# A change to a kernel

A Trainium2 kernel in raw Bass. Each change is traced through the code before it is run; then its result is given, and at the end why.

## The inputs

From the reference program:

~~~python
D_MODEL = 2048
BATCH = 1
SEQ = 512
DEPTH = 2
HEAD_DIM = 128
ROPE_DIM = HEAD_DIM // 4
ROPE_THETA = 500000.0
Q_BLOCK = 128
NSA_HEADS = 6
NSA_KV_HEADS = 2
NSA_GROUP = NSA_HEADS // NSA_KV_HEADS
CMP_LEN = 32
CMP_STRIDE = 16
SLC_LEN = 64
SLC_TOPK = 16
WINDOW = 512
FORCE_BONUS = 1.0e4
GDN_HEADS = 6
GDN_CONV = 4
GDN_CHUNK = 64
SB_HEADS = 4
NSA_W = NSA_HEADS * HEAD_DIM
KV_W = NSA_KV_HEADS * HEAD_DIM
GDN_W = GDN_HEADS * HEAD_DIM
SB_W = SB_HEADS * HEAD_DIM
MIX_W = NSA_W + GDN_W + SB_W
IN_SPLITS = (NSA_W, KV_W, KV_W, KV_W, KV_W, KV_W, KV_W, 3 * NSA_HEADS, NSA_W,
             3 * GDN_W, GDN_HEADS, GDN_HEADS, GDN_W,
             SB_W, SB_W, SB_W, SB_W)
IN_COLS = sum(IN_SPLITS)
DEEPNORM_ALPHA = (2 * DEPTH) ** 0.25
DEEPNORM_BETA = (8 * DEPTH) ** -0.25
LN_EPS = 1e-5
RMS_EPS = 1e-6
NEG_INF = -1e30
kernel_name = 'hybrid_nsa_gdn_stickbreak_trunk'
~~~

## The kernel

This version passes the check below. Parts that the changes do not touch are left out, as marked.

~~~python
from contextlib import ExitStack
import numpy as np
import concourse.bass as bass
from concourse import mybir
F32 = mybir.dt.float32
F32R = mybir.dt.float32r
I32 = mybir.dt.int32
ALU = mybir.AluOpType
ACT = mybir.ActivationFunctionType
AX = mybir.AxisListType.X
P = 128
# ... lines 12 to 18 stand in the diff
N_CMP = (SEQ - CMP_LEN) // CMP_STRIDE + 1
SCALE = HD ** -0.5
ALPHA = (2 * DEPTH) ** 0.25
# ... lines 22 to 29 left out
KT = DM // P
TT = SEQ // P
# ... lines 32 to 34 left out
MIX_T = (NSA_W + GDN_W + SB_W) // P
SMALL_HALVES = 4
def mixed(tiles, m_each, m_first=0):
    items, m = [], m_first
    for i, t in enumerate(tiles):
        for half in range(2):
# ... lines 41 to 59 left out
LEVELS = (2, 4, 8, 16, 32)
def layout(has_next):
    group = len(group_items(has_next))
    at, n = {"group": SMALL_HALVES, "group_len": group}, SMALL_HALVES + KVH * group
# ... lines 64 to 84 left out
    SMALL_AT[_name] = (SMALL_W, _w)
    SMALL_W += _w
# ... lines 87 to 108 stand in the diff
    blocks["cmp_mul"] = seen.reshape(P, -1)
    rot = np.zeros((P, 2 * ROPE_HALF))
# ... lines 111 to 119 left out
    at, where = 0, {}
# ... lines 121 to 123 left out
    return np.concatenate([np.asarray(b, np.float32) for b in blocks.values()], 1), where
def build(nc, x, positions, c, b_mod, mod0, small_cols, stream, small, lns, const, out, where, layers=DEPTH):
    x_norm = nc.dram_tensor("x_norm", (TT, P, DM), F32, kind="Internal").ap()
    ctx = ExitStack()
    with ctx:
        def sb(name, shape, dt=F32):
            return ctx.enter_context(nc.sbuf_tensor(name, shape, dt))
        h_hi = sb("h_hi", [P, KT, SEQ], F32R)
        h_lo = sb("h_lo", [P, KT, SEQ], F32R)
        yT = sb("yT", [P, MIX_T, SEQ])
        ring = sb("ring", [P, NS, HALF])
        w_hi = sb("w_hi", [P, 2, HALF], F32R)
        w_lo = sb("w_lo", [P, 2, HALF], F32R)
        acc = sb("acc", [P, DM])
        cst = sb("cst", [P, const.shape[1]])
        rope_cs = sb("rope_cs", [2 * ROPE_HALF, 2, SEQ])
# ... lines 140 to 145 stand in the diff
        modT = sb("modT", [P, 2, KT])
        ident_r = sb("ident_r", [P, P], F32R)
        causal_r = sb("causal_r", [P, P], F32R)
        h_mod = sb("h_mod", [P, 2, KT])
# ... lines 150 to 155 left out
        tiny = sb("tiny", [P, 40])
# ... lines 157 to 161 left out
        def C(name, parts=P):
            at, n = where[name]
            return cst[0:parts, at:at + n]
# ... lines 165 to 169 left out
        taps, gnorm = small_part("taps"), small_part("norm_g")
        ident, ones = C("ident"), C("ones")
# ... lines 172 to 177 left out
        bank = [ctx.enter_context(nc.psum_tensor(f"bank{i}", [P, SEQ], F32)) for i in range(8)]
        PJ, SB_, TB, OB, MB = bank[0:2], bank[2:4], bank[4:6], bank[6], bank[7]
        XT = [bank[4], bank[5], bank[2], bank[3]]
        ODD = [bank[0], bank[1], bank[6], bank[7]]
        def A(i, parts=P):
            return arena[0:parts, i, :]
        def tiles(ap):
# ... lines 185 to 196 stand in the diff
        qT, szq, z_raw, z_tanh = [A(8), A(9)], [A(10), A(11)], A(12), A(13)
        v_raw = [A(14), A(15)]
# ... lines 199 to 202 left out
        semaphores = {}
        def S(name):
# ... lines 205 to 212 stand in the diff
                   "o_used": 8, "rec_vn": 1, "rec_state": 1, "gdn_lv_y": 1, "lb_ready": 1,
                   "sb_exp": 1, "sb_pv": 1}
# ... lines 215 to 218 left out
        def after(name, n):
            return n + CREDITS.get(name, 0)
# ... lines 221 to 223 left out
            S(name)
        block = ctx.enter_context(nc.Block())
# ... lines 226 to 234 stand in the diff
        sb_2_fill = spread(2 * KT, [1] * SB_STEPS)
        sb_3_fill = spread(KT, [1, 1, 1] + [0] * (SB_STEPS - 3))
# ... lines 237 to 260 left out
        def _(sp):
# ... lines 262 to 270 left out
            for l in range(layers):
# ... lines 272 to 278 left out
                def load(first, n):
                    with sp.Fori(0, n // NS) as n4:
                        for i in range(NS):
                            sp.wait_ge(S(f"raw_free{i}"), n4 + ((HALVES_AT[l] + first) // NS + 1))
# ... lines 283 to 287 left out
                if l < layers - 1:
                    sp.wait_ge(S("y_ready"), after("y_ready", l * 16 + NSA_H + GDN_H))
# ... lines 290 to 299 left out
        def _(pe):
            mm, tr = pe.matmul, pe.transpose
            def each_tile(dst, lhs, rhs):
                for t in range(TT):
# ... lines 304 to 313 stand in the diff
                    at = slice(t * P, (t + 1) * P)
                    last = tr(dst[:, at], src[:, at], ident)
                return last
            def column_tile(tile, split, b, k0, k1):
                for k in range(k0, k1):
                    half, i = divmod(k, KT // 2)
                    if k == 0:
                        pe.wait_ge(S("p_copied"), tile)
                    if i == 0 or k == k0:
                        pe.wait_ge(S("split_ready"), split + half + 1)
# ... lines 324 to 342 left out
            for l in range(layers):
# ... lines 344 to 371 left out
                for t in range(TT):
                    last = mm(MB[:, t * 32:t * 32 + N_SMALL], A(16, N_SMALL)[:, t * P:(t + 1) * P],
                              ident[0:N_SMALL, 0:N_SMALL], start=True, stop=True)
                last.then_inc(S("smallT_done"), 1)
# ... lines 376 to 382 stand in the diff
                        column_tile(l * LAYER_TILES + g * GROUP_TILES + tile,
                                    split_of_group(l, g) + 2 * tile, tile % 2, k0, k1)
# ... lines 385 to 430 left out
                    for r in range(GROUP):
                        H = G * GROUP + r
                        q = qT[r % 2]
                        for s in range(NSA_STEPS):
# ... lines 435 to 463 left out
                            if s == 2:
                                pe.wait_ge(S("cmp_pT_ready"), H + 1)
                                pe.wait_ge(S("y_ready"), after("y_ready", l * 16 + g * GROUP + r))
# ... lines 467 to 484 left out
                                last.then_inc(S("pv_done"), 1)
                    if l < DEPTH - 1:
# ... lines 487 to 504 stand in the diff
                    for s in range(GDN_STEPS):
# ... lines 506 to 512 stand in the diff
                            transposes(TB[0], A(0)).then_inc(S("gdn_kT"), 1)
                        if s == 1:
# ... lines 515 to 520 stand in the diff
                            transposes(MB, A(17)).then_inc(S("gdn_iT"), 1)
# ... lines 522 to 581 stand in the diff
                        if fill is sb_3_fill:
                            for i, k0, k1 in parts(fill, s):
# ... lines 584 to 586 left out
                        if s == 0:
                            pe.wait_ge(S("y_ready"), after("y_ready", l * 16 + NSA_H + GDN_H + h))
                            pe.wait_ge(S("p_copied"), after("p_copied", tile_of_lot(l, GDN_H + h) + 3))
                            transposes(MB, raw[:, 2, TAPS - 1:]).then_inc(S("sb_vT"), 1)
# ... lines 591 to 655 left out
        def _(act):
            def fn(*args, **kw):
                made = act.activation(*args, **kw)
                act.drain()
                return made
# ... lines 661 to 666 left out
            def copy_ended(l, h, fill, s):
                for i in ended(fill, s):
                    copy_lot(l, h + (1 if i < LOT - 1 else 2), (i + 1) % LOT)
# ... lines 670 to 680 left out
            for l in range(layers):
                for k in range(KT):
                    if k % 2 == 0 or k == 1:
                        act.wait_ge(S("h_even"), l * (KT // 2) + k // 2 + 1)
                    if k % 2:
# ... lines 686 to 688 left out
                        fn(A(16 + k % 4), XT[k % 4][:, :], ACT.Identity, scale=h_mod[:, 0, k:k + 1],
                           bias=h_mod[:, 1, k:k + 1]).then_inc(S("h_odd"), 1)
# ... lines 691 to 714 left out
                with act.Fori(0, KVH) as g:
# ... lines 716 to 747 left out
                    for r in range(GROUP):
                        H = G * GROUP + r
                        for s in range(NSA_STEPS):
# ... lines 751 to 759 left out
                            if s == 0:
                                act.wait_ge(S("cmp_scored2"), H + 1)
                                fn(cmp_s, cmp_s, ACT.Exp).then_inc(S("cmp_exp"), 1)
                            if 1 <= s <= 8:
# ... lines 764 to 766 left out
                                fn(prob[u % 2][:, 0:w], SB_[(u + 1) % 2][:, 0:w], ACT.Exp, scale=SCALE,
                                   bias=tiny[:, u:u + 1], accum_out=tiny[:, 8 + u:9 + u]).then_inc(S("exp_done"), 1)
                            if 2 <= s <= 9:
# ... lines 770 to 773 left out
                                fn(probT[u % 2][:, 0:w], TB[(u + 1) % 2][:, 0:w], ACT.Copy)\
                                    .then_inc(S("pt_ready"), 1)
# ... lines 776 to 804 stand in the diff
                    for s in range(GDN_STEPS):
                        if s < GDN_STEPS - 1:
# ... lines 807 to 859 stand in the diff
                    for s in range(SB_STEPS):
                        if not last:
                            copy_ended(l, h + GDN_H, fill, s)
                        elif ended(fill, s):
                            copy_lot(l, N_LOTS - 1, LOT - 1)
                        if s == 0:
                            act.wait_ge(S("y_ready"), after("y_ready", l * 16 + NSA_H + GDN_H + h))
                        if s == (3 if last else 0):
                            fn(A(4), raw[:, 3, TAPS - 1:], ACT.Tanh, scale=0.5).then_inc(S("sb_ztanh"), 1)
                        if s < TT:
# ... lines 870 to 874 left out
                            fn(e, e, ACT.Ln, bias=1.0).then_inc(S("sb_ln"), 1)
                        if 1 <= s <= TT:
# ... lines 877 to 879 left out
                            fn(A(16 - s % 2)[:, 0:w], A(13 + (s - 1) % 2)[:, 0:w], ACT.Exp).then_inc(S("sb_exp"), 1)
                        if last and s >= 3:
                            for k in range((s - 3) * 5, (s - 2) * 5):
                                fn(h_hi[:, k, :], yT[:, k, :], ACT.Copy).then_inc(S("y_hi"), 1)
# ... lines 884 to 906 left out
                fn(tiny[:, 20:24], tiny[:, 16:20], ACT.Exp, scale=-0.5).then_inc(S("rstd_ready"), 1)
                act.wait_ge(S("nmr_ready"), l + 1)
                for t in range(2 if l < layers - 1 else 1):
                    fn(xres[:, t, :], xres[:, t, :], ACT.Identity, scale=tiny[:, 20 + t:21 + t],
                       bias=tiny[:, 36 + t:37 + t]).then_inc(S("norm_act"), 1)
# ... lines 912 to 918 left out
        @block.gpsimd
        def _(pool):
# ... lines 921 to 927 stand in the diff
            pool.wait_ge(S("const_in"), 48)
            two_pi = 2 * np.pi
            c1 = 6.28125
            c2 = float(np.float32(two_pi - c1))
# ... lines 932 to 934 left out
            def ts(*args):
                pool.tensor_scalar(*args)
                pool.drain()
            pool.tensor_copy(n, pos.bitcast(I32))
            pool.drain()
            ts(angle, n, C("misc", 32)[:, 0:1], None, M)
            for i, phase in enumerate((np.pi / 2, 0.0)):
# ... lines 942 to 945 left out
                for step, c_ in enumerate((c1, c2, c3)):
                    ts(part, n, -c_, None, M)
                    pool.tensor_tensor(r, part, angle if step == 0 else r, Ad)
                    pool.drain()
# ... lines 950 to 992 left out
        def _(dve):
            def drained(op):
                def run(*args, **kw):
                    made = op(*args, **kw)
# ... lines 997 to 999 left out
            tt, ts, stt, cp, reduce, reciprocal, bn_stats, bn_aggr, fill = map(drained, (
                dve.tensor_tensor, dve.tensor_scalar, dve.scalar_tensor_tensor, dve.tensor_copy,
                dve.tensor_reduce, dve.reciprocal, dve.bn_stats, dve.bn_aggr, dve.memset))
            M, Ad, Su, Mx = ALU.mult, ALU.add, ALU.subtract, ALU.max
# ... lines 1004 to 1036 left out
            for l in range(layers):
# ... lines 1038 to 1081 left out
                with dve.Fori(0, KVH) as g:
# ... lines 1083 to 1107 left out
                    first = CMP_LEN - 1
# ... lines 1109 to 1116 left out
                    for r in range(GROUP):
# ... lines 1118 to 1155 left out
                        stt(yT[:, bass.ds(g * GROUP + r, 1), :].rearrange("p a n -> p (a n)"), OB[:, :], 0.5,
                            szq[r % 2], M, M).then_inc(S("y_ready"), 1)
# ... lines 1158 to 1163 left out
                per_token = lambda i: over(coef_h[:, i, :].unsqueeze(2), BIG)
                conv_heads = taps.rearrange("p (k h) -> p k h", h=GDN_H)
                def conv(h, src, dst, part, first, end):
                    if first == 0:
                        dve.wait_ge(S("p_copied"), after("p_copied", tile_of_lot(l, h) + src + 1))
                    for k in range(first, end):
                        tap, x_ = conv_h[:, k, part:part + 1], raw[:, src, k:k + SEQ]
                        if k == 0:
                            ts(A(dst), x_, tap, None, M)
                        else:
                            stt(A(dst), x_, tap, A(dst), M, Ad)
                    if end == TAPS:
                        sync().then_inc(S("gdn_conv"), 1)
# ... lines 1177 to 1251 stand in the diff
                            tt(tiles(A(9)), tiles(TB[0][:, :]), per_token(5), M)
# ... lines 1253 to 1289 stand in the diff
                def stick(h, kind, items, first_k, more=0):
                    last = kind == "sb_3"
                    B = l * SB_H + h
                    for i in range(2):
                        dve.wait_ge(S("p_copied"), after("p_copied", tile_of_lot(l, GDN_H + h) + i + 1))
                        ts(A(i), raw[:, i, TAPS - 1:], (1.0, SCALE)[i], None, M).then_inc(S(f"raw_used{i}"), 1)
                    sync().then_inc(S("sb_qk"), 1)
                    dve.wait_ge(S("sb_vT"), B + 1)
                    cp(A(2), MB[:, :]).then_inc(S("sb_v"), 1)
                    dve.sem_inc(S("raw_used2"), 1)
                    def silu_of_z():
                        dve.wait_ge(S("sb_ztanh"), B + 1)
                        stt(A(3), A(4), 1.0, raw[:, 3, TAPS - 1:], Ad, M).then_inc(S("raw_used3"), 1)
# ... lines 1303 to 1386 left out
def weight_stream(w_mod, w_in, w1_k, w1_v, w_out):
# ... lines 1388 to 1394 left out
    def part(l, first, items, k_first=0):
        for item in items:
            loads.append(lot_tile(l, first + item[1])[item[2]] if item[0] == "C"
                         else mod_half(l, 2, item[1] + 2 * k_first))
    for l in range(DEPTH):
        for g in range(KVH):
            tiles = [halves(columns(w_in, start, g)[l]) for start in (C_KC, C_VC, C_KS, C_VS, C_KW, C_VW)]
# ... lines 1402 to 1423 left out
def small_weights(w2_k, w2_v, conv_w, norm_g, pe_k, pe_v, dt_bias, a_log, ln_g, ln_b):
    taps = conv_w.reshape(DEPTH, TAPS * 18, P).swapaxes(1, 2)
    rows = [np.broadcast_to(v[:, None, :], (DEPTH, P, GDN_H)) for v in (dt_bias, a_log)]
    before = [np.roll(v, 1, 0).reshape(DEPTH, KT, P).swapaxes(1, 2) for v in (ln_g, ln_b)]
# ... lines 1428 to 1432 left out
def kernel(x, c, positions, w_mod, b_mod, w_in, w_out, ln_g, ln_b, cmp_pe_k, cmp_pe_v, cmp_w1_k,
# ... lines 1434 to 1449 left out
    args = [nc.dram_tensor(n, a.shape, mybir.dt.from_np(a.dtype), kind="ExternalInput").ap()
# ... lines 1451 to 1455 left out
~~~

## The check

Each version is built for the chip and then run in the instruction-level simulator with its race detector on. The run must end, and the outputs must be finite and agree with the reference within bounds. A version can fail by a data race, a semaphore race, a deadlock, NaN or inf, wrong values, a read of memory that it has not written, or a refusal by the build. The simulator fills memory that was never written with NaN and refuses most reads of bytes that still belong to an earlier tile. The race detector takes semaphore waits and drains, with what follows from them, as order. Queue order serves between TensorE's matmuls and transposes, except in the row-tile case below; on another engine it does not order a compute instruction's write after an earlier compute instruction's read, whatever the distance. It also counts as data races, when nothing orders them, two engines on one PSUM bank and 32-partition quadrant, reads included; two matmuls from different row tiles of one tiling mode into one bank and quadrant; and two Pool instructions in which different Q7 cores both read or both write the same 16 partitions, the cores being counted from each operand's start partition. A wait on an engine's compute instruction covers its earlier compute instructions. Most reads of SBUF or PSUM bytes last written under another tensor's name are refused, padding included.

## Change 1, to the kernel above

~~~diff
--- before.py
+++ after.py
@@ -12,7 +12,7 @@
 DEPTH, SEQ, DM, HD = 2, 512, 2048, 128
 ROPE_HALF, ROPE_THETA = 16, 500000.0
 KVH, GROUP, CMP_LEN, CMP_STRIDE = 2, 3, 32, 16
-GDN_H, TAPS, CHUNK = 6, 4, 64
+GDN_H, TAPS, CHUNK, HALF_C = 6, 4, 128, 64
 SB_H = 4
 NSA_H = KVH * GROUP
 NSA_W, KV_W, GDN_W, SB_W = 6 * HD, 2 * HD, 6 * HD, 4 * HD
@@ -87,22 +87,20 @@
 def constants():
     r = np.arange(P)
     row, col = r[:, None], r[None, :]
-    same = row // CHUNK == col // CHUNK
     blocks = {
         "ident": (row == col),
         "ones": np.ones((P, P)),
         "after": (row > col),
         "causal": np.where(col <= row, 0.0, NEG),
         "past": (row < col),
-        "cumul": same & (row <= col),
-        "chunk": same,
-        "incl": same & (row >= col),
-        "ident_c": (row % CHUNK == col[:, :CHUNK]),
-        "merge1_c": (row % CHUNK // 2 == col[:, :CHUNK] // 2) & (row % 2 == 1) & (col[:, :CHUNK] % 2 == 0),
+        "cumul": (row <= col),
+        "incl": (row >= col),
+        "ident_c": (row % HALF_C == col[:, :HALF_C]),
+        "merge1_c": (row % HALF_C // 2 == col[:, :HALF_C] // 2) & (row % 2 == 1) & (col[:, :HALF_C] % 2 == 0),
     }
     for m in (1,) + LEVELS:
         lower = (row // (2 * m) == col // (2 * m)) & (row % (2 * m) >= m) & (col % (2 * m) < m)
-        blocks[f"mergeT{m}"] = lower.T
+        blocks[f"mergeT{m}"] = np.tile(lower.T[:HALF_C, :HALF_C], (2, 1))
     t = np.arange(TT)[None, :, None] * P + r[:, None, None]
     seen = (np.arange(N_CMP) * CMP_STRIDE + CMP_LEN - 1)[None, None, :] <= t
     blocks["cmp_add"] = np.where(seen, 0.0, NEG).reshape(P, -1)
@@ -140,6 +138,8 @@
         raw = sb("raw", [P, LOT, TAPS - 1 + SEQ])
         arena = sb("arena", [P, 20, SEQ])
         state = sb("state", [P, HD])
+        inv_T = sb("inv_T", [P, SEQ])
+        last_CT = sb("last_CT", [HALF_C, TT * HALF_C])
         vnew = sb("vnew", [P, 2, HD])
         sm_all = sb("sm_all", [P, SMALL_W])
         cact = sb("cact", [P, 2, KT])
@@ -185,12 +185,16 @@
             return ap.rearrange("p (t n) -> p t n", t=TT)
         def over(ap, shape):
             return ap.broadcast_to(shape)
-        BIG, NARROW = (P, TT, P), (P, TT, CHUNK)
+        BIG, NARROW, LOWER = (P, TT, P), (P, TT, HALF_C), (HALF_C, TT, HALF_C)
+        NW = TT * HALF_C
+        TOP, LOW = slice(0, HALF_C), slice(HALF_C, P)
         def narrow(ap):
-            return ap[:, 0:TT * CHUNK].rearrange("p (t n) -> p t n", t=TT)
+            return ap[:, 0:NW].rearrange("p (t n) -> p t n", t=TT)
         def own(ap, half):
-            at = slice(half * CHUNK, (half + 1) * CHUNK)
+            at = (TOP, LOW)[half]
             return tiles(ap)[at, :, at]
+        def cross(ap):
+            return tiles(ap)[TOP, :, LOW]
         blocks_kv = [arena[:, 2 * i:2 * i + 2, :].rearrange("p a b -> p (a b)") for i in range(2)]
         prob, probT = [A(0), A(1)], [A(2), A(3)]
         kS, kW, vS, vW = A(4), A(5), A(6), A(7)
@@ -205,8 +209,12 @@
             if name not in semaphores:
                 semaphores[name] = ctx.enter_context(nc.semaphore(name))
             return semaphores[name]
-        lv_buf = A(11)[:, TT * CHUNK:]
-        lv_n = narrow(lv_buf)
+        inv_both = A(11)
+        inv_n, invT_n = narrow(A(11)), narrow(A(11)[:, NW:])
+        lT_n = narrow(A(12))
+        masked = [narrow(A(14)), narrow(A(14)[:, NW:])]
+        lv_n = narrow(A(17))
+        lastT = last_CT[:, :].rearrange("p (t n) -> p t n", t=TT)
         hid_tanh = A(16, N_CMP)[:, 0:2 * HD].rearrange("p (a n) -> p a n", a=2)
         CREDITS = {"mod_used": NS, "split_used": 2, "p_copied": 1, "rot_used": 1, "exp_done": 1,
                    "pt_ready": 1, "pv_done": 1, "y_ready": 1, "sz_ready": 1,
@@ -226,9 +234,10 @@
         def spread(n, weights):
             at = [round(n * sum(weights[:s]) / sum(weights)) for s in range(len(weights) + 1)]
             return [b - a for a, b in zip(at, at[1:])]
-        REC = 3 + 2 * len(LEVELS) + 1
-        GDN_STEPS = REC + 2 * (SEQ // CHUNK) + 1
-        gdn_weights = [3] * 3 + [1.2] * (REC - 3) + [1] * (GDN_STEPS - REC)
+        N_LEVELS = len(LEVELS) + 1
+        REC = 3 + 2 * N_LEVELS + 1
+        GDN_STEPS = REC + 2 * TT + 1
+        gdn_weights = [3] * 3 + [1.1] * (REC - 3) + [1.3] * (GDN_STEPS - REC)
         gdn_fill = spread(LOT * KT, gdn_weights)
         SB_STEPS = TT + 2
         sb_fill = spread(LOT * KT, [1, 1, 1, 1, 1.3, 1.3])
@@ -304,10 +313,10 @@
                     at = slice(t * P, (t + 1) * P)
                     last = mm(dst[:, at], lhs[:, at], rhs[:, at], start=True, stop=True)
                 return last
-            def each_narrow(dst, lhs, rhs):
+            def each_block(dst, lhs, rhs):
                 for t in range(TT):
-                    last = mm(narrow(dst)[:, t, :], lhs[:, t * P:(t + 1) * P], narrow(rhs)[:, t, :],
-                              start=True, stop=True)
+                    for rows in (TOP, LOW):
+                        last = mm(dst[rows, t, :], lhs[rows, t, :], rhs[rows, t, :], start=True, stop=True)
                 return last
             def transposes(dst, src):
                 for t in range(TT):
@@ -376,7 +385,7 @@
                 pe.wait_ge(S("g_ready"), l + 1)
                 g_all = coef[:, 0, :, :].rearrange("p t h -> p (t h)")
                 mm(SB_[0][:, 0:24], C("cumul"), g_all, start=True, stop=True)
-                mm(SB_[0][:, 24:48], C("chunk"), g_all, start=True, stop=True).then_inc(S("gc_done"), 1)
+                mm(SB_[0][:, 24:48], ones, g_all, start=True, stop=True).then_inc(S("gc_done"), 1)
                 with pe.Fori(0, KVH) as g:
                     G = l * KVH + g
                     def load_tile(tile, k0=0, k1=KT):
@@ -487,18 +496,20 @@
                         reduce_mod(acc, g + (sums_before[l] + 1))
                 def front(h, part):
                     F = l * GDN_H + h
-                    if part == 2:
+                    if part == "norm_k":
                         pe.wait_ge(S("gdn_sq"), F * 2 + 1)
                         mm(MB[:, :], ones, A(2), start=True, stop=True).then_inc(S("gdn_norm"), 1)
-                    if part == 5:
+                    if part == "norm_q":
                         pe.wait_ge(S("gdn_sq"), F * 2 + 2)
                         pe.wait_ge(S("gdn_rsqrt"), F * 2 + 1)
                         mm(MB[:, :], ones, A(3), start=True, stop=True).then_inc(S("gdn_norm"), 1)
-                    if part == 7:
+                    if part == "decay":
                         pe.wait_ge(S("gdn_gsel"), F + 1)
-                        pe.wait_ge(S("gdn_rsqrt"), F * 2 + 2)
-                        mm(MB[:, :], ones, A(12), start=True, stop=True).then_inc(S("gdn_gcb"), 1)
-                def delta(h, pipelined):
+                        mm(SB_[1][:, :], ones, A(12), start=True, stop=True).then_inc(S("gdn_gcb"), 1)
+                def tail(h):
+                    pe.wait_ge(S("gdn_osq"), l * GDN_H + h + 1)
+                    mm(SB_[1][:, :], ones, A(13), start=True, stop=True).then_inc(S("gdn_no"), 1)
+                def delta(h, first, last):
                     D = l * GDN_H + h
                     def ready(name):
                         pe.wait_ge(S(name), D + 1)
@@ -506,7 +517,7 @@
                         lot_products(l, h, gdn_fill, s)
                         if s == 0:
                             ready("gdn_k")
-                            pe.wait_ge(S("rec_state"), after("rec_state", D * 9))
+                            pe.wait_ge(S("rec_state"), after("rec_state", D * 5))
                             each_tile(TB[1], A(0), A(0)).then_inc(S("gdn_kk"), 1)
                             ready("gdn_q")
                             each_tile(SB_[0], A(7), A(0)).then_inc(S("gdn_qk"), 1)
@@ -515,6 +526,8 @@
                             ready("gdn_egb")
                             ready("gdn_lower")
                             transposes(MB, A(3)).then_inc(S("gdn_lT"), 1)
+                            if not first:
+                                tail(h - 1)
                         if s == 2:
                             ready("gdn_lT_copied")
                             ready("gdn_intra")
@@ -522,60 +535,63 @@
                         for v in range(len(LEVELS)):
                             if s == 3 + 2 * v:
                                 pe.wait_ge(S("gdn_ct"), D * 5 + v + 1)
-                                pe.wait_ge(S("gdn_T"), D * 5 + v + 1)
-                                each_narrow(TB[1], A(15 - v % 2), A(11)).then_inc(S("gdn_CT"), 1)
+                                pe.wait_ge(S("gdn_T"), D * 6 + v + 1)
+                                each_block(narrow(TB[1]), masked[v % 2], inv_n).then_inc(S("gdn_CT"), 1)
                             if s == 4 + 2 * v:
-                                if v == 0:
+                                pe.wait_ge(S("gdn_lv"), D * 6 + v + 1)
+                                each_block(narrow(SB_[0]), invT_n, lv_n)
+                                each_block(narrow(SB_[0][:, NW:]), lv_n, invT_n).then_inc(S("gdn_TCT"), 1)
+                                if v == 1:
                                     pe.wait_ge(S("y_ready"), after("y_ready", l * 16 + NSA_H + h))
-                                if v < len(LEVELS) - 1:
-                                    pe.wait_ge(S("gdn_lv_n"), D * 4 + v + 1)
-                                    each_narrow(SB_[0], A(13), lv_buf).then_inc(S("gdn_TCTn"), 1)
-                                pe.wait_ge(S("gdn_lv_y"), after("gdn_lv_y", D * 5 + v + 1))
-                                each_tile(SB_[1], A(17), A(13)).then_inc(S("gdn_TCT"), 1)
-                                if v == 1:
                                     ready("gdn_v")
                                     transposes(OB, A(10)).then_inc(S("gdn_vT"), 1)
+                        if s == REC - 3:
+                            pe.wait_ge(S("gdn_T"), D * 6 + 6)
+                            for t in range(TT):
+                                made = mm(narrow(TB[1])[LOW, t, :], lastT[:, t, :], inv_n[TOP, t, :], start=True, stop=True)
+                            made.then_inc(S("gdn_CT"), 1)
+                        if s == REC - 2:
+                            pe.wait_ge(S("gdn_lv"), D * 6 + 6)
+                            pe.wait_ge(S("gdn_Tt"), D * 2 + 1)
+                            for t in range(TT):
+                                made = mm(narrow(SB_[0])[TOP, t, :], lv_n[LOW, t, :], own(inv_T, 1)[:, t, :],
+                                          start=True, stop=True)
+                            made.then_inc(S("gdn_TCT"), 1)
                         if s == REC - 1:
-                            pe.wait_ge(S("gdn_T"), D * 5 + 5)
-                            ready("gdn_Tt")
-                            each_tile(TB[0], A(1), A(13)).then_inc(S("gdn_w"), 1)
+                            pe.wait_ge(S("gdn_Tt"), D * 2 + 2)
+                            each_tile(TB[0], A(1), inv_T).then_inc(S("gdn_w"), 1)
                         if REC <= s < GDN_STEPS - 1:
                             i, second = (s - REC) // 2, (s - REC) % 2
-                            t, half = i // 2, i % 2
-                            at = slice(i * CHUNK, (i + 1) * CHUNK)
-                            rows = slice(half * CHUNK, (half + 1) * CHUNK)
+                            at = slice(i * P, (i + 1) * P)
                             if not second:
+                                mm(SB_[0][:, 0:HD], inv_T[:, at], A(8)[:, at], start=True, stop=False)
                                 if i == 0:
                                     ready("gdn_w_copied")
                                     ready("gdn_qh")
                                     ready("gdn_i_copied")
-                                pe.wait_ge(S("rec_state"), after("rec_state", D * 9 + i + 1))
-                                mm(SB_[half][rows, 0:HD], A(13)[:, at], A(8)[:, t * P:(t + 1) * P],
-                                   start=True, stop=False)
-                                mm(SB_[half][rows, 0:HD], A(18)[:, at], state[:, :],
+                                pe.wait_ge(S("rec_state"), after("rec_state", D * 5 + i + 1))
+                                mm(SB_[0][:, 0:HD], A(18)[:, at], state[:, :],
                                    start=False, stop=True).then_inc(S("rec_v"), 1)
                                 mm(OB[:, at], state[:, :], A(6)[:, at], start=True, stop=False)
-                                if pipelined:
-                                    front(h + 1, i)
+                                if not last:
+                                    front(h + 1, ("norm_k", "decay", "norm_q", None)[i])
                             else:
-                                pe.wait_ge(S("rec_vn"), after("rec_vn", D * 8 + i + 1))
-                                mm(TB[half][:, 0:HD], A(9)[:, t * P:(t + 1) * P], vnew[:, half, :],
+                                pe.wait_ge(S("rec_vn"), after("rec_vn", D * 4 + i + 1))
+                                mm(TB[i % 2][:, 0:HD], A(9)[:, at], vnew[:, i % 2, :],
                                    start=True, stop=True).then_inc(S("rec_kv"), 1)
-                                last = mm(OB[:, at], vnew[:, half, :], A(16)[:, at], start=False, stop=True)
-                                if i == SEQ // CHUNK - 1:
-                                    last.then_inc(S("gdn_o"), 1)
-                        if s == GDN_STEPS - 1:
-                            ready("gdn_osq")
-                            mm(SB_[1][:, :], ones, A(14), start=True, stop=True).then_inc(S("gdn_no"), 1)
+                                made = mm(OB[:, at], vnew[:, i % 2, :], A(16)[:, at], start=False, stop=True)
+                                if i == TT - 1:
+                                    made.then_inc(S("gdn_o"), 1)
+                        if s == GDN_STEPS - 1 and last:
+                            tail(h)
                 pe.wait_ge(S("y_ready"), after("y_ready", l * 16 + NSA_H))
                 if l < DEPTH - 1:
                     pe.wait_ge(S("mod_copied"), 2 * l + 4)
-                for part, k in ((2, 0), (5, 6), (7, 12)):
+                for part, k in (("norm_k", 0), ("decay", 6), ("norm_q", 12)):
                     column_tile(tile_of_lot(l, 1), split_of_lot(l, 1), 0, k, min(k + 6, KT))
                     front(0, part)
-                with pe.Fori(0, GDN_H - 1) as h:
-                    delta(h, True)
-                delta(GDN_H - 1, False)
+                for h in range(GDN_H):
+                    delta(h, h == 0, h == GDN_H - 1)
                 def stick(h, fill):
                     B = l * SB_H + h
                     for s in range(SB_STEPS):
@@ -776,29 +792,35 @@
                 start_sums(sums_before[l] + (3 if l < DEPTH - 1 else 1), acc[0:1, :], l, 2)
                 def front(h, part):
                     F = l * GDN_H + h
-                    if part == -1:
+                    if part == "tanh_k":
                         act.wait_ge(S("gdn_conv"), F * 3 + 1)
                         fn(A(2), A(0), ACT.Tanh, scale=0.5).then_inc(S("gdn_tanh"), 1)
-                    if part == 1:
+                    if part == "tanh_q":
+                        act.wait_ge(S("gdn_conv"), F * 3 + 2)
+                        fn(A(3), A(7), ACT.Tanh, scale=0.5).then_inc(S("gdn_tanh"), 1)
+                    if part == "square_k":
                         act.wait_ge(S("gdn_silu"), F * 2 + 1)
                         fn(A(2), A(0), ACT.Square).then_inc(S("gdn_sq"), 1)
-                    if part == 2:
-                        act.wait_ge(S("gdn_conv"), F * 3 + 2)
-                        fn(A(3), A(7), ACT.Tanh, scale=0.5).then_inc(S("gdn_tanh"), 1)
-                    if part == 3:
+                    if part == "square_q":
                         act.wait_ge(S("gdn_silu"), F * 2 + 2)
                         fn(A(3), A(7), ACT.Square).then_inc(S("gdn_sq"), 1)
+                    if part == "norm_k":
+                        act.preload_act_table_set("natural_log_exp_and_others")
                         act.wait_ge(S("gdn_norm"), F * 2 + 1)
                         fn(A(2), MB[:, :], ACT.Ln, scale=0.25, bias=tiny[:, 32:33])
                         fn(A(2), A(2), ACT.Exp, scale=-0.5, bias=tiny[:, 34:35]).then_inc(S("gdn_rsqrt"), 1)
-                    if part == 5:
+                    if part == "norm_q":
                         act.wait_ge(S("gdn_norm"), F * 2 + 2)
                         fn(A(3), MB[:, :], ACT.Ln, scale=0.25, bias=tiny[:, 32:33])
                         fn(A(3), A(3), ACT.Exp, scale=-0.5, bias=tiny[:, 35:36]).then_inc(S("gdn_rsqrt"), 1)
-                    if part == 8:
+                    if part == "decay":
                         act.wait_ge(S("gdn_d"), F + 1)
                         fn(A(5), A(5), ACT.Exp, scale=-1.0).then_inc(S("gdn_decay"), 1)
-                def delta(h, pipelined):
+                def tail(h):
+                    act.wait_ge(S("gdn_no"), l * GDN_H + h + 1)
+                    fn(A(15), SB_[1][:, :], ACT.Ln, scale=1.0 / HD, bias=tiny[:, 32:33])
+                    fn(A(15), A(15), ACT.Exp, scale=-0.5, bias=tiny[:, 34:35]).then_inc(S("gdn_ro"), 1)
+                def delta(h, first, last):
                     D = l * GDN_H + h
                     def ready(name):
                         act.wait_ge(S(name), D + 1)
@@ -807,53 +829,50 @@
                             copy_ended(l, h, gdn_fill, s)
                         if s == 0:
                             ready("gdn_gcb")
-                            act.wait_ge(S("rec_state"), after("rec_state", D * 9))
-                            fn(A(4), MB[:, :], ACT.Exp).then_inc(S("gdn_egb"), 1)
+                            act.wait_ge(S("rec_state"), after("rec_state", D * 5))
+                            fn(A(4), SB_[1][:, :], ACT.Exp).then_inc(S("gdn_egb"), 1)
                         if s == 1:
                             ready("gdn_lT")
-                            fn(A(12), MB[:, :], ACT.Copy).then_inc(S("gdn_lT_copied"), 1)
+                            for half in range(2):
+                                fn(lT_n[(TOP, LOW)[half]], own(MB, half), ACT.Copy)
+                            fn(lastT, cross(MB), ACT.Copy).then_inc(S("gdn_lT_copied"), 1)
+                            if not first:
+                                tail(h - 1)
                         if s == 2:
                             ready("gdn_iT")
                             fn(A(16), MB[:, :], ACT.Copy).then_inc(S("gdn_i_copied"), 1)
                             act.wait_ge(S("gdn_conv"), D * 3 + 3)
                             fn(A(5), A(10), ACT.Tanh, scale=0.5).then_inc(S("gdn_vtanh"), 1)
                             fn(A(18), raw[:, 3, TAPS - 1:], ACT.Tanh, scale=0.5).then_inc(S("gdn_ztanh"), 1)
-                        for v in range(len(LEVELS)):
+                        for v in range(N_LEVELS):
                             if s == 3 + 2 * v:
-                                act.wait_ge(S("gdn_CT"), D * 5 + v + 1)
-                                if v < len(LEVELS) - 1:
-                                    fn(lv_n, narrow(TB[1]), ACT.Copy).then_inc(S("gdn_lv_n"), 1)
-                                for half in range(2):
-                                    rows = slice(half * CHUNK, (half + 1) * CHUNK)
-                                    act.activation(own(A(17), half), narrow(TB[1])[rows], ACT.Copy)
-                                act.drain().then_inc(S("gdn_lv_y"), 1)
-                                if v == len(LEVELS) - 1 and pipelined:
-                                    front(h + 1, -1)
+                                act.wait_ge(S("gdn_CT"), D * 6 + v + 1)
+                                rows = slice(0, P) if v < N_LEVELS - 1 else LOW
+                                fn(lv_n[rows], narrow(TB[1])[rows], ACT.Copy).then_inc(S("gdn_lv"), 1)
+                                if v >= N_LEVELS - 2 and not last:
+                                    front(h + 1, ("tanh_k", "tanh_q")[v - (N_LEVELS - 2)])
                         if s == REC - 1:
                             ready("gdn_w")
                             fn(A(18), TB[0][:, :], ACT.Copy, scale=-1.0).then_inc(S("gdn_w_copied"), 1)
+                            if not last:
+                                front(h + 1, "square_k")
                         if REC <= s < GDN_STEPS - 1 and (s - REC) % 2 == 0:
                             i = (s - REC) // 2
-                            rows = slice(i % 2 * CHUNK, (i % 2 + 1) * CHUNK)
-                            act.wait_ge(S("rec_v"), D * 8 + i + 1)
-                            fn(vnew[rows, i % 2, :], SB_[i % 2][rows, 0:HD], ACT.Copy).then_inc(S("rec_vn"), 1)
-                            if pipelined:
-                                front(h + 1, i)
+                            act.wait_ge(S("rec_v"), D * 4 + i + 1)
+                            fn(vnew[:, i % 2, :], SB_[0][:, 0:HD], ACT.Copy).then_inc(S("rec_vn"), 1)
+                            if not last:
+                                front(h + 1, ("norm_k", "square_q", "norm_q", "decay")[i])
                         if s == GDN_STEPS - 1:
                             ready("gdn_o")
-                            fn(A(14), OB[:, :], ACT.Square).then_inc(S("gdn_osq"), 1)
-                            if pipelined:
-                                front(h + 1, 8)
-                            ready("gdn_no")
-                            fn(A(15), SB_[1][:, :], ACT.Ln, scale=1.0 / HD, bias=tiny[:, 32:33])
-                            fn(A(15), A(15), ACT.Exp, scale=-0.5, bias=tiny[:, 34:35]).then_inc(S("gdn_ro"), 1)
+                            fn(A(13), OB[:, :], ACT.Square).then_inc(S("gdn_osq"), 1)
+                            if last:
+                                tail(h)
                             copy_ended(l, h, gdn_fill, s)
-                for part in range(-1, 9):
+                for part in ("tanh_k", "tanh_q", "square_k", "norm_k", "square_q", "norm_q", "decay"):
                     front(0, part)
                 copy_lot(l, 1, 0)
-                with act.Fori(0, GDN_H - 1) as h:
-                    delta(h, True)
-                delta(GDN_H - 1, False)
+                for h in range(GDN_H):
+                    delta(h, h == 0, h == GDN_H - 1)
                 def stick(h, fill):
                     B = l * SB_H + h
                     last = fill is sb_3_fill
@@ -921,7 +940,7 @@
             for name, n in CREDITS.items():
                 pool.sem_inc(S(name), n)
             pool.memset(raw[:, :, 0:TAPS - 1], 0.0)
-            pool.memset(vnew[:, :, :], 0.0)
+            pool.memset(inv_T[:, :], 0.0)
             for i, v in enumerate((RMS_EPS, LN_EPS, float(np.log(0.5)), float(np.log(0.5 * SCALE)))):
                 pool.memset(tiny[:, 32 + i:33 + i], v)
             pool.drain().then_inc(S("pool_ready"), 1)
@@ -1177,75 +1196,79 @@
                         dve.sem_inc(S(f"raw_used{src}"), 1)
                 def front(h, part):
                     F = l * GDN_H + h
-                    if part == -3:
-                        one_head = slice(h, h + 1) if isinstance(h, int) else bass.ds(h, 1)
+                    if part == "conv_k0":
+                        one_head = slice(h, h + 1)
                         cp(coef_h[:, :, :], coef[:, :, :, one_head].rearrange("p a t h -> p (a t) h").rearrange(
                             "p (a t) h -> p a (t h)", t=TT))
                         cp(conv_h[:, :, :].rearrange("p t x -> p (t x)"),
                            conv_heads[:, :, one_head].rearrange("p k h -> p (k h)"))
                         conv(h, 0, 0, 1, 0, 2)
-                    if part == -2:
+                    if part == "conv_k1":
                         conv(h, 0, 0, 1, 2, TAPS)
-                    if part == -1:
+                    if part == "conv_q0":
                         conv(h, 1, 7, 0, 0, 2)
-                    if part == 0:
+                    if part == "conv_q1":
+                        conv(h, 1, 7, 0, 2, TAPS)
+                        tt(tiles(A(12)), over(C("cumul").unsqueeze(1), BIG), per_token(0), M).then_inc(S("gdn_gsel"), 1)
+                    if part == "silu_k":
                         dve.wait_ge(S("gdn_tanh"), F * 2 + 1)
                         stt(A(0), A(2), 1.0, A(0), Ad, M).then_inc(S("gdn_silu"), 1)
-                        conv(h, 1, 7, 0, 2, 3)
-                    if part == 1:
-                        conv(h, 1, 7, 0, 3, TAPS)
-                        tt(tiles(A(12)), over(C("cumul").unsqueeze(1), BIG), per_token(0), M).then_inc(S("gdn_gsel"), 1)
-                    if part == 2:
+                    if part == "silu_q":
                         dve.wait_ge(S("gdn_tanh"), F * 2 + 2)
                         stt(A(7), A(3), 1.0, A(7), Ad, M).then_inc(S("gdn_silu"), 1)
                         conv(h, 2, 10, 2, 0, 1)
-                    if part == 3:
-                        conv(h, 2, 10, 2, 1, 3)
-                    if part == 4:
-                        conv(h, 2, 10, 2, 3, TAPS)
+                    if part == "conv_v":
+                        conv(h, 2, 10, 2, 1, TAPS)
                         dve.wait_ge(S("gdn_rsqrt"), F * 2 + 1)
                         tt(A(0), A(0), A(2), M).then_inc(S("gdn_k"), 1)
-                    if part == 6:
+                    if part == "decay":
+                        dve.wait_ge(S("gdn_gcb"), F + 1)
+                        tt(tiles(A(5)), tiles(SB_[1][:, :]), per_token(3), Su)
+                        ts(A(5), A(5), 0.0, None, Mx).then_inc(S("gdn_d"), 1)
+                    if part == "scale_q":
                         dve.wait_ge(S("gdn_rsqrt"), F * 2 + 2)
                         tt(A(7), A(7), A(3), M).then_inc(S("gdn_q"), 1)
-                    if part == 7:
-                        dve.wait_ge(S("gdn_gcb"), F + 1)
-                        tt(tiles(A(5)), tiles(MB[:, :]), per_token(3), Su)
-                        ts(A(5), A(5), 0.0, None, Mx).then_inc(S("gdn_d"), 1)
-                def delta(h, pipelined):
+                        dve.wait_ge(S("gdn_decay"), F + 1)
+                        tt(tiles(A(2)), tiles(A(5)), per_token(1), M)
+                        tt(tiles(A(17)), tiles(A(5)), over(C("incl").unsqueeze(1), BIG), M)
+                def tail(h):
+                    dve.wait_ge(S("gdn_ro"), l * GDN_H + h + 1)
+                    tt(A(13), OB[:, :], A(15), M)
+                    stt(yT[:, h + NSA_H, :], A(13), gnorm, A(19), M, M).then_inc(S("y_ready"), 1)
+                def delta(h, first, last):
                     D = l * GDN_H + h
                     def ready(name):
                         dve.wait_ge(S(name), D + 1)
                     def mask(v):
                         m = ((1,) + LEVELS)[v]
-                        return tt(tiles(A(14 + v % 2)), tiles(A(12)), over(C(f"mergeT{m}").unsqueeze(1), BIG), M)
+                        return tt(masked[(v + 1) % 2], lT_n, over(C(f"mergeT{m}").unsqueeze(1), NARROW), M)
                     fill(state[:, :], 0.0)
                     sync().then_inc(S("rec_state"), 1)
-                    ready("gdn_decay")
-                    tt(tiles(A(2)), tiles(A(5)), per_token(1), M)
                     ready("gdn_kk")
                     tt(A(3), TB[1][:, :], A(2), M).then_inc(S("gdn_lower"), 1)
-                    tt(tiles(A(17)), tiles(A(5)), over(C("incl").unsqueeze(1), BIG), M)
+                    for half in range(2):
+                        rows = (TOP, LOW)[half]
+                        dve.tensor_tensor(inv_n[rows], own(A(3), half),
+                                          over(C("merge1_c")[rows].unsqueeze(1), LOWER), M)
+                    sync()
+                    tt(inv_n, over(C("ident_c").unsqueeze(1), NARROW), inv_n, Su)
                     ready("gdn_qk")
                     tt(A(17), SB_[0][:, :], A(17), M).then_inc(S("gdn_intra"), 1)
-                    T = narrow(A(11))
-                    for half in range(2):
-                        rows = slice(half * CHUNK, (half + 1) * CHUNK)
-                        dve.tensor_tensor(T[rows], own(A(3), half),
-                                          over(C("merge1_c")[rows].unsqueeze(1), (CHUNK, TT, CHUNK)), M)
-                    sync()
-                    tt(T, over(C("ident_c").unsqueeze(1), NARROW), T, Su)
                     ready("gdn_lT_copied")
                     mask(1).then_inc(S("gdn_ct"), 1)
                     mask(0)
-                    tt(tiles(A(13)), over(ident.unsqueeze(1), BIG), tiles(A(14)), Su)
+                    tt(invT_n, over(C("ident_c").unsqueeze(1), NARROW), masked[1], Su)
                     sync().then_inc(S("gdn_T"), 1)
-                    for v in range(len(LEVELS)):
+                    for v in range(N_LEVELS):
                         if v < len(LEVELS) - 1:
                             mask(v + 2).then_inc(S("gdn_ct"), 1)
                         if v == 0:
                             ready("gdn_vtanh")
                             stt(A(10), A(5), 1.0, A(10), Ad, M).then_inc(S("gdn_v"), 1)
+                            ready("gdn_egb")
+                            tt(A(6), A(7), A(4), M).then_inc(S("gdn_qh"), 1)
+                            if not first:
+                                tail(h - 1)
                         if v == 1:
                             ready("gdn_kT")
                             tt(tiles(A(1)), tiles(TB[0][:, :]), per_token(4), M)
@@ -1253,37 +1276,37 @@
                         if v == 2:
                             ready("gdn_vT")
                             tt(tiles(A(8)), tiles(OB[:, :]), per_token(2), M)
-                        if v == 3:
-                            ready("gdn_egb")
-                            tt(A(6), A(7), A(4), M).then_inc(S("gdn_qh"), 1)
                         if v == 4:
                             ready("gdn_ztanh")
                             stt(A(19), A(18), 1.0, raw[:, 3, TAPS - 1:], Ad, M).then_inc(S("raw_used3"), 1)
-                        if v >= 2 and pipelined:
-                            front(h + 1, v - 5)
+                        if not last:
+                            for part in ((), (), ("conv_k0",), ("conv_k1", "conv_q0"), ("conv_q1",), ("silu_k",))[v]:
+                                front(h + 1, part)
+                        dve.wait_ge(S("gdn_TCT"), D * 6 + v + 1)
                         if v < len(LEVELS) - 1:
-                            dve.wait_ge(S("gdn_TCTn"), D * 4 + v + 1)
-                            tt(T, T, narrow(SB_[0]), Su)
-                        dve.wait_ge(S("gdn_TCT"), D * 5 + v + 1)
-                        tt(A(13), A(13), SB_[1][:, :], Su)
-                        sync().then_inc(S("gdn_T" if v < len(LEVELS) - 1 else "gdn_Tt"), 1)
-                    for i in range(SEQ // CHUNK):
-                        dve.wait_ge(S("rec_kv"), D * 8 + i + 1)
-                        end = (i + 1) * CHUNK - 1
+                            tt(inv_both, inv_both, SB_[0][:, :], Su)
+                            sync().then_inc(S("gdn_T"), 1)
+                        elif v == len(LEVELS) - 1:
+                            tt(inv_n, inv_n, narrow(SB_[0]), Su).then_inc(S("gdn_T"), 1)
+                            for half in range(2):
+                                rows = (TOP, LOW)[half]
+                                dve.tensor_tensor(own(inv_T, half), invT_n[rows], narrow(SB_[0][:, NW:])[rows], Su)
+                            sync().then_inc(S("gdn_Tt"), 1)
+                        else:
+                            ts(cross(inv_T), narrow(SB_[0])[TOP], -1.0, None, M).then_inc(S("gdn_Tt"), 1)
+                    for i in range(TT):
+                        dve.wait_ge(S("rec_kv"), D * 4 + i + 1)
+                        end = (i + 1) * P - 1
                         stt(state[:, :], state[:, :], A(4)[:, end:end + 1], TB[i % 2][:, 0:HD], M, Ad)\
                             .then_inc(S("rec_state"), 1)
-                        if pipelined:
-                            front(h + 1, i)
-                    ready("gdn_ro")
-                    tt(A(14), OB[:, :], A(15), M)
-                    yt = yT[:, bass.ds(h + NSA_H, 1), :].rearrange("p a n -> p (a n)") if pipelined else \
-                        yT[:, h + NSA_H, :]
-                    stt(yt, A(14), gnorm, A(19), M, M).then_inc(S("y_ready"), 1)
-                for part in range(-3, 8):
+                        if not last:
+                            front(h + 1, ("silu_q", "conv_v", "decay", "scale_q")[i])
+                    if last:
+                        tail(h)
+                for part in ("conv_k0", "conv_k1", "conv_q0", "conv_q1", "silu_k", "silu_q", "conv_v", "decay", "scale_q"):
                     front(0, part)
-                with dve.Fori(0, GDN_H - 1) as h:
-                    delta(h, True)
-                delta(GDN_H - 1, False)
+                for h in range(GDN_H):
+                    delta(h, h == 0, h == GDN_H - 1)
                 def split_y(k):
                     dve.wait_ge(S("y_hi"), l * MIX_T + k + 1)
                     tt(h_lo[:, k, :], yT[:, k, :], h_hi[:, k, :].bitcast(F32), Su).then_inc(S("y_split"), 1)
~~~

### Trace

1. Hunks in order.
- Header: `CHUNK` 64 to 128, `HALF_C = 64`.
- Constants: "chunk" removed, "cumul" and "incl" over 128 rows, the `mergeT` blocks now [128,64].
- New SBUF `inv_T` [128,512] and `last_CT` [64,256].
- Views `cross`, `inv_n`, `invT_n`, `lT_n`, `masked`, `lv_n`, `lastT`; REC and GDN_STEPS.
- PE: `each_block` with 64-row tiles, `gc_done` with `ones`, named `front` parts, `tail`, a sixth merge level, a four-chunk recurrence.
- ACT, Pool (memset of `inv_T` for `vnew`) and DVE to match; head loops unrolled.
- Banks: MB (norms, transposes), SB_[0], SB_[1] (decay, output norm), TB, OB.

2. Constants and space. `ones` and `ident_c` exist. In `cst`, "chunk" frees 512 B and six mergeT blocks free 6·64·4 = 1536 B. The new tensors take 2048 + 1024 B, so growth is 1024 B. Sizes of several tensors are left out, so no total can be formed.

3. Sizes. N_LEVELS = 6, REC = 3+12+1 = 16, GDN_STEPS = 16+8+1 = 25. Recurrence steps 16..23 give i = 0..3. REC-3 = 13 equals ACT's 3+2·5, REC-2 = 14, REC-1 = 15.

4. Do two row tiles meet in one bank and quadrant? `each_block` runs TOP (rows 0-63 into partitions 0-63) and LOW (64-127 into 64-127): disjoint quadrants. At s=13 row tile 0 writes TB[1] LOW, earlier written from row tile 64. The wait `gdn_T, D * 6 + 6` follows DVE's wait on `gdn_TCT` 5, a PE increment later than all those writes. At s=14 row tile 64 writes SB_[0] TOP; `gdn_Tt` 1 comes from the same chain and from DVE's last SB_[0] read. At s=16 the full-height matmul follows `gdn_Tt` 2, itself after `gdn_TCT` 6. Ordered.

5. Counts per head.
- `gdn_ct`: mask(1), then v=0..3, 5 in all; PE asks D*5+v+1.
- `gdn_T`: 1 + 4 + 1 = 6. `gdn_Tt`: 2. `gdn_CT`, `gdn_TCT`: 5+1. `gdn_lv`: 6.
- `rec_state`: 1+4 = 5. `rec_v`, `rec_vn`, `rec_kv`: 4.
With the credit of 1, `after("rec_state", D*5)` needs all of the previous head. All agree.

6. Mask buffers. mask(v) writes `masked[(v + 1) % 2]`, and PE's v reads mask(v+1), which is `masked[v % 2]`. mask(0) and mask(2) share slot 1, and mask(2) follows the drained `invT_n` operation. mask(3) reuses slot 0 after DVE's wait on `gdn_TCT` 1, later than PE's read. A(12) is last masked at v=3; "conv_q1" rewrites it at v=4. Closed.

7. Algebra. `lastT` holds L21 transposed, so s=13 gives L21·Inv11 in LOW. s=14 uses it as lhsT against Inv22 transposed, giving (Inv22·L21·Inv11)ᵀ in TOP. DVE stores its negative in `cross(inv_T)`. The opposite corner stays at Pool's zero because nothing else writes it. `inv_both` minus the whole of SB_[0] matches the halves 0:256 and 256:512, all written by the two `each_block` calls. The decay is exp(gc_i − gc_j), and the state factor sits at column (i+1)·128−1. Totals from `ones` are sums over the 128-token chunk. Values are right.

8. Does `coef_h` change too early? "conv_k0" of h+1 runs at v=2, after per_token(2) there and 4, 5 at v=1. per_token(1) and (3) now lie in h+1's own front. Closed.

9. SB_[1]. Decay of h+1 is written at i=1, read by DVE at i=2 and by ACT at s=0. `tail(h-1)` overwrites it at s=1 after `ready("gdn_egb")` and `ready("gdn_lower")`, which cover both readers. ACT reads the norm and increments `gdn_ro`; DVE waits for it at v=0. PE's next decay write waits on `gdn_gsel` from v=4. Closed. For head 0 the `y_ready` wait precedes the front.

10. MB and OB. norm_k at i=0 follows `ready("gdn_i_copied")`; norm_q waits `gdn_rsqrt` 1; `transposes(MB, A(3))` follows `gdn_lower`, later than `gdn_q`, which needed `gdn_rsqrt` 2. OB of h-1 is read by DVE's tail at v=0; PE's `transposes(OB, A(10))` at s=6 waits `y_ready` for NSA_H+h. Each OB chunk's start clears bits for the whole bank, as the Trainium skill's PSUM page says, but the earlier chunk's pair is already closed, and its data stays.

11. Recurrence, i=0, 1, 3. SB_[0] at i+1 follows PE's wait on `rec_vn` of i, ACT's read. `vnew[:, i % 2]` is rewritten after `rec_v` of i, later than PE's readers of i-2. TB[0] at i=2 follows `rec_state` of i=1's start, hence DVE's read of i=0. TB[1] at i=1 follows `gdn_lv` 6. `state` is read by PE before `rec_kv`. At i=3 `gdn_o` follows, and ACT's Square writes A(13).

12. Arena. lv_n in A(17) is written by ACT at s=3 after `gdn_iT`; DVE refills A(17) in "scale_q" at i=3, after PE's s=14 read. A(5) from "decay" is read by DVE before ACT's tanh at s=2. A(18) is overwritten at s=15 after `gdn_w`, which follows DVE's v=4 read through `gdn_Tt`. A(3) is overwritten by "tanh_q" after `gdn_conv` 2, and PE's transposition ended before `gdn_lT`. A(13) is rewritten by DVE's tail after `gdn_ro`, later than PE's read. Closed.

13. Can it deadlock? Head h's fill: 64 products over weight 35. Tile 0 ends at s=2, tile 1 at s=10, tile 2 at s=18, tile 3 at s=24. The q convolution of h+1 (v=3) needs the copy at s=2; the v convolution (i=0) that at s=10. The copy at s=10 needs `raw_used2` from h's "conv_v", done in h-1; the one at s=18 needs `raw_used3` from v=4. Fronts: ACT tanh_k at s=11 needs conv_k1 (v=3), tanh_q at s=13 needs conv_q1 (v=4), square_k at s=15 needs silu_k (v=5), all issued before DVE's wait on that v's TCT. ACT's square_q at i=1 needs silu_q at DVE i=0, and decay at i=3 needs DVE i=2. In the last head ACT's `tail(h)` precedes `copy_ended`, so stick's `raw_used0` can come. No cycle.

14. Operand legality. DVE takes at most one PSUM input here; SBUF pairs start in the same quadrant. No Pool operand is in PSUM. `own(MB, half)` and `own(inv_T, half)` call `rearrange` on the tensor itself where the older lines slice first; nothing printed settles that, nor `preload_act_table_set`. These are left as builder risk.

15. Weighing. No ordering, count or value fault was found. The riskiest new access is the s=13/14 pair, which swaps row tiles into banks last written by the other row tile, closed by `pe.wait_ge(S("gdn_T"), D * 6 + 6)` and the `gdn_Tt` wait. The forecast is a pass, with remaining doubt on the builder's acceptance of the handle views and on left-out lines.

Verdict before the run: it passes the check (chance of passing: 75 in 100).

### Result

The version passed the check. It also gave the right result on a Trainium2 chip.

## Why change 1 passed

A near version deadlocked:

~~~text
DeadlockException: Deadlock detected!
simulate(): machine quiescent with 11 timeline(s) still parked — deadlock:
  Core 0: ACT waits for DVE, DVE waits for ACT.
  The program has branches, so an instruction said to be still to come may never run.
  Core 0: ACT is stuck at I-9978 (EventSemaphore, just before kernel.py:676): raw_used0 (Sem120) is 7 and must be >= 8. DVE I-14350 (TensorScalarPtr, kernel.py:1017) would add 1, but comes 7 instructions after I-14333, where DVE is stuck; 8 more instructions would add to it.
[cut]
~~~

From that version to this one (the hunks that bear on the fault; 6 others are left out):

~~~diff
--- before.py
+++ after.py
@@ -828,5 +826,6 @@
                         act.wait_ge(S(name), D + 1)
                     for s in range(GDN_STEPS):
-                        copy_ended(l, h, gdn_fill, s)
+                        if s < GDN_STEPS - 1:
+                            copy_ended(l, h, gdn_fill, s)
                         if s == 0:
                             ready("gdn_gcb")
@@ -869,11 +868,10 @@
                             if last:
                                 tail(h)
+                            copy_ended(l, h, gdn_fill, s)
                 for part in ("tanh_k", "tanh_q", "square_k", "norm_k", "square_q", "norm_q", "decay"):
                     front(0, part)
                 copy_lot(l, 1, 0)
-                delta(0, True, False)
-                with act.Fori(1, GDN_H - 1) as h:
-                    delta(h, False, False)
-                delta(GDN_H - 1, False, True)
+                for h in range(GDN_H):
+                    delta(h, h == 0, h == GDN_H - 1)
                 def stick(h, fill):
                     B = l * SB_H + h
~~~

The easiest place to break is ACT's last step, s = 24, in the last GDN head. The fourth tile ends there, so `copy_ended` calls `copy_lot(l, h + 2, 0)`: for h = 5 that is lot 7, slot 0. It needs the `raw_used0` increment for lot 6, which DVE gives only in `stick`, after `if last: tail(h)`. That tail waits for `gdn_ro`, which ACT gives in its own `tail(h)`, after `gdn_o`, the Square and `gdn_no`.

In the passing version, `if s < GDN_STEPS - 1:` skips the early call, and `copy_ended(l, h, gdn_fill, s)` stands after Square and `tail(h)`.

The near version ran `copy_ended` first at every step. Its message fits: ACT stuck with `raw_used0` at 7 and needing 8, while DVE's TensorScalarPtr I-14350, which would add 1, lies behind I-14333. I-14333 is likely DVE's `gdn_ro` wait and I-14350 likely the first scaling in `stick`; the message names neither. The body of `copy_lot` is left out, and no run moved the copy alone.

The deciding rule comes from code and message: in-order ACT must not wait for an increment that DVE gives only after ACT's own later work.

The trace in hindsight. Step 13 decided it: "In the last head ACT's `tail(h)` precedes `copy_ended`, so stick's `raw_used0` can come" is the line the near version lacked. Its fill recounts: 9 + 14.3 + 11.7 = 35, with cumulative products 16 at s = 2, 33 at s = 10, 50 at s = 18 and 64 at s = 24. Step 13 rested on the left-out bodies of `ended` and `copy_lot`. The build and run settle step 14's doubts about `own(MB, half)`, `own(inv_T, half)` and `preload_act_table_set`, and step 2's open space total. Step 15 ranked the row-tile swap as riskiest; no run tests that place.

To carry over. When a pipelined head loop is rearranged, check the last head: a look-ahead copy that needs a buffer freed by the next stage must stand after the work which lets the other engine leave this stage.
